# A change to a kernel

A Trainium2 kernel in Tile. Each change is traced through the code before it is run; then its result is given, and at the end why.

## The reference

~~~python
import math
import jax, jax.numpy as jnp
from jax import lax
import numpy as np
D_MODEL = 2048
BATCH = 1
SEQ = 512
DEPTH = 1
CHUNK = 64
N_META = 16
HEAD_DIM = 128
SB_HEADS = 8
FOX_HEADS = 8
SB_WIDTH = SB_HEADS * HEAD_DIM
FOX_WIDTH = FOX_HEADS * HEAD_DIM
MIX_WIDTH = SB_WIDTH + FOX_WIDTH
C_IN = 3 * SB_WIDTH + 4 * FOX_WIDTH + FOX_HEADS
Q_BLOCK = 128
PEER_HEADS = 8
PEER_TOPK = 16
N_KEYS = 128
N_EXPERTS = N_KEYS * N_KEYS
D_KEY = 256
PEER_BLOCK = 128
EPS = 1e-6
kernel_name = "hymba_sbfox_peer_block"
def rms_norm(x, gain):
    xf = x.astype(jnp.float32)
    y = xf * lax.rsqrt(jnp.mean(xf * xf, axis=-1, keepdims=True) + EPS)
    return y.astype(x.dtype) * gain
def to_query_blocks(a):
    b, l = a.shape[:2]
    return jnp.moveaxis(a.reshape((b, l // Q_BLOCK, Q_BLOCK) + a.shape[2:]), 1, 0)
def from_query_blocks(a):
    a = jnp.moveaxis(a, 0, 1)
    b, nb, qb = a.shape[:3]
    return a.reshape(b, nb * qb, -1)
def stick_breaking_attention(q, k, v):
    L = k.shape[1]
    k_pos = jnp.arange(L)
    scale = 1.0 / math.sqrt(HEAD_DIM)
    starts = jnp.arange(L // Q_BLOCK, dtype=jnp.int32) * Q_BLOCK
    def block(args):
        qb, start = args
        q_pos = start + jnp.arange(Q_BLOCK)
        z = jnp.einsum('bqhd,bkhd->bhqk', qb, k).astype(jnp.float32) * scale
        visible = k_pos[None, :] < q_pos[:, None]
        log_1mb = jnp.where(visible, jax.nn.log_sigmoid(-z), 0.0)
        after = lax.cumsum(log_1mb, axis=3, reverse=True) - log_1mb
        w = jnp.where(visible, jnp.exp(jax.nn.log_sigmoid(z) + after), 0.0)
        return jnp.einsum('bhqk,bkhd->bqhd', w.astype(v.dtype), v)
    out = lax.map(block, (to_query_blocks(q), starts))
    return from_query_blocks(out)
def forgetting_attention(q, k, v, log_f):
    L = k.shape[1]
    k_pos = jnp.arange(L)
    scale = 1.0 / math.sqrt(HEAD_DIM)
    cum_f = lax.cumsum(log_f, axis=1)
    cum_f_k = jnp.transpose(cum_f, (0, 2, 1))
    starts = jnp.arange(L // Q_BLOCK, dtype=jnp.int32) * Q_BLOCK
    def block(args):
        qb, fq, start = args
        q_pos = start + jnp.arange(Q_BLOCK)
        z = jnp.einsum('bqhd,bkhd->bhqk', qb, k).astype(jnp.float32) * scale
        logits = z + jnp.transpose(fq, (0, 2, 1))[..., None] - cum_f_k[:, :, None, :]
        visible = k_pos[None, :] <= q_pos[:, None]
        p = jax.nn.softmax(jnp.where(visible, logits, -jnp.inf), axis=-1)
        return jnp.einsum('bhqk,bkhd->bqhd', p.astype(v.dtype), v)
    out = lax.map(block, (to_query_blocks(q), to_query_blocks(cum_f), starts))
    return from_query_blocks(out)
def mixer_sublayer(h, w_in, b_forget, fox_q_gain, fox_k_gain, sb_out_gain, fox_out_gain, w_out):
    B, L, _ = h.shape
    proj = h @ w_in
    s3 = 3 * SB_WIDTH
    sb_q, sb_k, sb_v, fq, fk, fv, fgate, flogit = jnp.split(
        proj,
        [SB_WIDTH, 2 * SB_WIDTH, s3, s3 + FOX_WIDTH, s3 + 2 * FOX_WIDTH,
         s3 + 3 * FOX_WIDTH, s3 + 4 * FOX_WIDTH],
        axis=-1)
    def heads(a, n):
        return a.reshape(B, L, n, HEAD_DIM)
    sb = stick_breaking_attention(heads(sb_q, SB_HEADS), heads(sb_k, SB_HEADS), heads(sb_v, SB_HEADS))
    log_f = jax.nn.log_sigmoid((flogit + b_forget).astype(jnp.float32))
    fox = forgetting_attention(rms_norm(heads(fq, FOX_HEADS), fox_q_gain),
                               rms_norm(heads(fk, FOX_HEADS), fox_k_gain),
                               heads(fv, FOX_HEADS), log_f)
    merged = jnp.concatenate(
        [rms_norm(sb, sb_out_gain),
         rms_norm(fox, fox_out_gain) * jax.nn.sigmoid(fgate)], axis=-1)
    return merged @ w_out
def peer_sublayer(h, w_query, sub_keys, u, v):
    B, L, D = h.shape
    blocks = h.reshape(-1, PEER_BLOCK, D)
    def block(hb):
        q = (hb @ w_query).reshape(PEER_BLOCK, PEER_HEADS, 2, D_KEY // 2)
        s = jnp.einsum('thpc,hpnc->thpn', q, sub_keys).astype(jnp.float32)
        top_s, top_i = lax.top_k(s, PEER_TOPK)
        cand_s = (top_s[:, :, 0, :, None] + top_s[:, :, 1, None, :]).reshape(PEER_BLOCK, PEER_HEADS, -1)
        cand_i = (top_i[:, :, 0, :, None] * N_KEYS + top_i[:, :, 1, None, :]).reshape(PEER_BLOCK, PEER_HEADS, -1)
        best_s, best_j = lax.top_k(cand_s, PEER_TOPK)
        idx = jnp.take_along_axis(cand_i, best_j, axis=-1)
        g = jax.nn.softmax(best_s, axis=-1)
        u_sel = jnp.take(u, idx, axis=0)
        a = jax.nn.gelu(jnp.einsum('thkd,td->thk', u_sel, hb), approximate=False)
        v_sel = jnp.take(v, idx, axis=0)
        return jnp.einsum('thk,thkd->td', (g * a).astype(hb.dtype), v_sel)
    return lax.map(block, blocks).reshape(B, L, D)
def setup_inputs(seed: int = 0) -> dict:
    key = jax.random.key(seed)
    ks = jax.random.split(key, 15)
    f32 = jnp.float32
    nrm = lambda k, shape, s: jax.random.normal(k, shape, f32) * s
    gain = lambda k, shape: 1.0 + 0.02 * jax.random.normal(k, shape, f32)
    return {
        "x": nrm(ks[0], (BATCH, SEQ, D_MODEL), 1.0),
        "meta_tokens": nrm(ks[1], (N_META, D_MODEL), 1.0),
        "norm_mix": gain(ks[2], (DEPTH, D_MODEL)),
        "w_in": nrm(ks[3], (DEPTH, D_MODEL, C_IN), D_MODEL ** -0.5),
        "b_forget": jax.random.uniform(ks[4], (DEPTH, FOX_HEADS), f32, 1.0, 4.0),
        "fox_q_gain": gain(ks[5], (DEPTH, HEAD_DIM)),
        "fox_k_gain": gain(ks[6], (DEPTH, HEAD_DIM)),
        "sb_out_gain": gain(ks[7], (DEPTH, SB_WIDTH)),
        "fox_out_gain": gain(ks[8], (DEPTH, FOX_WIDTH)),
        "w_out": nrm(ks[9], (DEPTH, MIX_WIDTH, D_MODEL), MIX_WIDTH ** -0.5),
        "norm_ffn": gain(ks[10], (DEPTH, D_MODEL)),
        "peer_w_query": nrm(ks[11], (DEPTH, D_MODEL, PEER_HEADS * D_KEY), D_MODEL ** -0.5),
        "peer_sub_keys": nrm(ks[12], (DEPTH, PEER_HEADS, 2, N_KEYS, D_KEY // 2), (D_KEY // 2) ** -0.5),
        "peer_u": nrm(ks[13], (DEPTH, N_EXPERTS, D_MODEL), D_MODEL ** -0.5),
        "peer_v": nrm(ks[14], (DEPTH, N_EXPERTS, D_MODEL), PEER_HEADS ** -0.5),
    }
def reference(x, meta_tokens, norm_mix, w_in, b_forget, fox_q_gain, fox_k_gain,
              sb_out_gain, fox_out_gain, w_out, norm_ffn, peer_w_query, peer_sub_keys,
              peer_u, peer_v):
    B, S, D = x.shape
    l_pad = ((S + N_META + Q_BLOCK - 1) // Q_BLOCK) * Q_BLOCK
    meta = jnp.broadcast_to(meta_tokens[None].astype(x.dtype), (B, N_META, D))
    pad = jnp.zeros((B, l_pad - S - N_META, D), x.dtype)
    h = jnp.concatenate([meta, x, pad], axis=1)
    for l in range(DEPTH):
        h = h + mixer_sublayer(rms_norm(h, norm_mix[l]), w_in[l], b_forget[l],
                               fox_q_gain[l], fox_k_gain[l], sb_out_gain[l],
                               fox_out_gain[l], w_out[l])
        h = h + peer_sublayer(rms_norm(h, norm_ffn[l]), peer_w_query[l],
                              peer_sub_keys[l], peer_u[l], peer_v[l])
    return h[:, N_META:N_META + S]
_drawn_inputs = setup_inputs
def setup_inputs(seed=0):
    import zlib
    import numpy as np
    out = dict(_drawn_inputs(seed))
    spreads = {}
    factors = {'fox_q_gain': 4.804,
     'fox_k_gain': 4.974,
     'sb_out_gain': 8.268,
     'fox_out_gain': 15.421,
     'norm_ffn': 8.418}
    for name, (base, spread) in spreads.items():
        noise = np.random.default_rng([zlib.crc32(name.encode()), seed]).standard_normal(out[name].shape)
        drawn = base * np.exp(spread * noise) if base else spread * noise
        out[name] = __import__('jax').numpy.asarray(drawn.astype(out[name].dtype))
    for name, factor in factors.items():
        out[name] = (out[name] * factor).astype(out[name].dtype)
    return out
~~~

## The kernel

This version passes the check below. Parts that the changes do not touch are left out, as marked.

~~~python
import math
from contextlib import ExitStack
import concourse.bass as bass
import concourse.tile as tile
from concourse import mybir
from concourse.masks import make_identity
from concourse._compat import with_exitstack
F32 = mybir.dt.float32
F32R = mybir.dt.float32r
BF16 = mybir.dt.bfloat16
I32 = mybir.dt.int32
U32 = mybir.dt.uint32
AF = mybir.ActivationFunctionType
OP = mybir.AluOpType
AX = mybir.AxisListType
PSUM = bass.MemoryType.PSUM
DRAM = bass.MemoryType.DRAM
P = 128
T = 512
NM = 16
S = T + NM
D = 2048
KD = D // P
NH = 8
NTB = T // P
TOPK = 16
PH = 8
TD0 = 128
TD = T - TD0
NDB = TD // P
EPS = 1e-6
NEG = -1e30
H = D // 2
NAP = 8
JC = 16
LEAD = JC // 2 + 1
NSC = 6
AHEAD = 3
class Lanes:
    def __init__(self):
        self.q = {}
    def add(self, lane, gen, wait, m=False):
        self.q.setdefault(lane, []).append([gen, wait, m])
    def busy(self, lane):
        return bool(self.q.get(lane))
    def _step(self, lane):
        t = self.q[lane][0]
        try:
            t[1], t[2] = next(t[0])
        except StopIteration:
            self.q[lane].pop(0)
            return True
        return False
    def piece(self):
        m_used = False
        for lane in list(self.q):
            if not self.q[lane]:
                continue
            if self.q[lane][0][1] > 0:
                self.q[lane][0][1] -= 1
            while self.q[lane]:
                t = self.q[lane][0]
                if t[1] > 0 or (t[2] and m_used):
                    break
                m_used = m_used or t[2]
                self._step(lane)
    def catch_up(self, lane, n):
        while len(self.q.get(lane, ())) > n:
            self._step(lane)
    def drain(self):
        while any(self.q.values()):
            for lane in list(self.q):
                if self.q[lane]:
                    self._step(lane)
@with_exitstack
def hymba_peer(ctx: ExitStack, tc: tile.TileContext, xT, w_in, w_fl, b_fg, g_mix, g_q, g_k, g_merge,
               w_out, g_ffn, w_q, keysT, uT, u, v, out, dbg=None):
    nc = tc.nc
    dbg = dbg or {}
    def pool(name, bufs=1, **kw):
        return tc.tile_pool(name=name, bufs=bufs, **kw)
# ... lines 82 to 87 left out
    g_scr = scr.tile([P, P, TD], F32, name="g_scr")
    a_scr = scr.tile([P, P, TD], F32, name="a_scr")
    h_scr = scr.tile([T, D], F32, name="h_scr")
    nc.scalar.preload_act_table_set("natural_log_exp_and_others")
    ident = cst.tile([P, P], F32, name="ident")
    make_identity(nc, ident)
    identb = cst.tile([P, P], BF16, name="identb")
# ... lines 95 to 99 left out
    ones = cst.tile([P, P], F32, name="ones")
    nc.vector.memset(ones, 1.0)
    eps = cst.tile([P, 1], F32, name="eps")
    nc.vector.memset(eps, EPS)
    tmpc = tmpp.tile([P, P], F32, name="tmpc")
    nones = fc.tile([P, P], F32R, name="nones")
    nc.vector.memset(tmpc, -1.0)
    nc.vector.tensor_copy(nones, tmpc)
    ntri = fc.tile([P, P], F32R, name="ntri")
    tmpd = tmpp.tile([P, P], F32, name="tmpd")
    nc.gpsimd.affine_select(tmpd, tmpc, pattern=[[-1, P]], compare_op=OP.is_ge, fill=0.0,
                            base=0, channel_multiplier=1)
    nc.vector.tensor_copy(ntri, tmpd)
    msb = fc.tile([P, 2 * P], BF16, name="msb")
    nc.gpsimd.memset(msb, 0.0)
    nc.gpsimd.affine_select(msb, msb, pattern=[[1, 2 * P]], compare_op=OP.is_gt, fill=NEG,
                            base=-P, channel_multiplier=-1)
    mfx = fc.tile([P, P], BF16, name="mfx")
    nc.gpsimd.memset(mfx, 0.0)
    nc.gpsimd.affine_select(mfx, mfx, pattern=[[-1, P]], compare_op=OP.is_ge, fill=NEG,
                            base=0, channel_multiplier=1)
    sel = fc.tile([NH, NH], F32R, name="sel")
    self32 = tmpp.tile([NH, NH], F32, name="self32")
    nc.vector.memset(self32, -1.0)
    nc.gpsimd.affine_select(self32, self32, pattern=[[-1, NH]], compare_op=OP.is_equal, fill=0.0,
                            base=0, channel_multiplier=1)
    nc.vector.tensor_copy(sel, self32)
    iota16 = cst.tile([P, TOPK], F32, name="iota16")
    nc.gpsimd.iota(iota16, pattern=[[1, TOPK]], base=0, channel_multiplier=0,
                   allow_small_or_imprecise_dtypes=True)
    tcol = cst.tile([P, NDB], F32, name="tcol")
    nc.gpsimd.iota(tcol, pattern=[[P, NDB]], base=0, channel_multiplier=1,
                   allow_small_or_imprecise_dtypes=True)
    zero = cst.tile([P, P], F32, name="zero")
    nc.vector.memset(zero, 0.0)
    tmp.close()
    gmix = cst.tile([P, KD], F32, name="gmix")
    gffn = cst.tile([P, KD], F32, name="gffn")
    gmer = cst.tile([P, KD], F32, name="gmer")
    gq = cst.tile([P, 1], F32, name="gq")
    gqs = cst.tile([P, 1], F32, name="gqs")
    scale = 1.0 / math.sqrt(P)
    gk = cst.tile([P, 1], F32, name="gk")
    bfg = cst.tile([NH, 1], F32, name="bfg")
    def rsqrt(pl, ss, n, shape, tag):
        def tl(n):
            if callable(pl):
                return pl(shape, F32, n + tag)
            return pl.tile(shape, F32, name=n + tag, tag=n, bufs=1)
# ... lines 149 to 157 left out
        return y
    def split(hi, lo, src, lo_eng=None):
        nc.scalar.copy(hi, src)
        (lo_eng or nc.vector).tensor_tensor(lo, src, hi.bitcast(F32), op=OP.subtract)
    lanes = Lanes()
    ordered = {mybir.EngineType.PE, mybir.EngineType.Pool}
# ... lines 164 to 168 left out
    def pj(name):
        return psF.tile([P, 512], F32, name=name, tag="pj", bufs=4)
    def pmisc(name):
        return psF.tile([P, 512], F32, name=name, tag="m", bufs=1)
    def project(wsrc, hh, hl, ranges, nm, lo_eng=None, ps=None, hfs=(0, 1)):
        ps = ps or [pj(f"pj_{nm}_{i}") for i in range(len(ranges))]
        for hf in hfs:
            wr = wp.tile([P, KD // 2, P], F32, name=f"wr_{nm}_{hf}", tag="wr", bufs=2)
            nc.sync.dma_start(wr, wsrc[:, hf * 8:hf * 8 + 8, :])
            for qd in range(2):
                wh = wp.tile([P, 4, P], F32R, name=f"wh_{nm}_{hf}{qd}", tag="wh", bufs=4)
                wl = wp.tile([P, 4, P], F32R, name=f"wl_{nm}_{hf}{qd}", tag="wl", bufs=4)
                split(wh, wl, wr[:, qd * 4:qd * 4 + 4, :], lo_eng)
                for kk in range(4):
                    k = hf * 8 + qd * 4 + kk
                    for n, (wt, ht) in enumerate(((wh, hh), (wh, hl), (wl, hh))):
                        for i, (lo, hi) in enumerate(ranges):
                            nc.tensor.matmul(ps[i][:, :hi - lo], wt[:, kk, :], ht[k][:, lo:hi],
                                             start=(k == 0 and n == 0), stop=(k == KD - 1 and n == 2))
                lanes.piece()
        return ps
    with ExitStack() as fctx:
        rawx = ExitStack()
        raw = rawx.enter_context(pool("raw", 16))
        KV = [(0, 264), (264, 528)]
        QR = [(NM, S)]
        raws = [None] * 16
        with ExitStack() as actx:
            at = actx.enter_context(pool("at", 2))
            qk = actx.enter_context(pool("qk", 1))
            def t2(shape, dtype, name):
                return at.tile(shape, dtype, name=name, tag="t2", bufs=15)
            hh, hl = [], []
            flr = raw.tile([P, KD, NH], F32, name="flr", tag="raw")
            flh = raw.tile([P, KD, NH], F32R, name="flh", tag="raw")
            fll = raw.tile([P, KD, NH], F32R, name="fll", tag="raw")
            ssq = raw.tile([P, S], F32, name="ssq", tag="raw")
            rstd = raw.tile([P, S], F32, name="rstd", tag="rstd", bufs=1)
            fps = [psZ.tile([P, 512], F32, name=f"pfl{i}", tag="z") for i in range(2)]
            q0 = pj("pq0")
            wq0 = {}
            for k in range(KD):
                if k % 8 == 0:
                    wr = wp.tile([P, KD // 2, P], F32, name=f"wr_q0_{k}", tag="wr", bufs=2)
                x = raw.tile([P, S], F32, name=f"xr{k}", tag="raw")
                nc.sync.dma_start(x, xT[:, k, :])
                if k == 0:
                    nc.sync.dma_start(gmix, g_mix)
                if k % 8 == 0:
                    for y in range(k, k + 8, 4):
                        nc.sync.dma_start(wr[:, y - k:y - k + 4, :], w_in[0][:, y:y + 4, :])
                        if y == 0:
                            nc.sync.dma_start(flr, w_fl)
                if k % 4 == 0:
                    wh = wp.tile([P, 4, P], F32R, name=f"wh_q0_{k}", tag="wh", bufs=4)
                    wl = wp.tile([P, 4, P], F32R, name=f"wl_q0_{k}", tag="wl", bufs=4)
                    split(wh, wl, wr[:, k % 8:k % 8 + 4, :])
                    if k == 0:
                        split(flh, fll, flr)
                sq = t2([P, S], F32, f"sq{k}")
                nc.scalar.activation(sq, x, AF.Square)
                if k == 0:
                    nc.gpsimd.tensor_copy(ssq, sq)
                else:
                    nc.gpsimd.tensor_tensor(ssq, ssq, sq, op=OP.add)
                xg = t2([P, S], F32, f"xg{k}")
                nc.vector.tensor_scalar(xg, x, gmix[:, k:k + 1], None, op0=OP.mult)
                a = big.tile([P, S], F32R, name=f"hh{k}", tag="hh")
                b = big.tile([P, S], F32R, name=f"hl{k}", tag="hl")
                split(a, b, xg)
                hh.append(a)
                hl.append(b)
                for n, (wt, ft, ht) in enumerate(((wh, flh, a), (wh, flh, b), (wl, fll, a))):
                    se = dict(start=(k == 0 and n == 0), stop=(k == KD - 1 and n == 2))
                    nc.tensor.matmul(q0, wt[:, k % 4, :], ht[:, NM:], **se)
                    for i, (lo, hi) in enumerate(KV):
                        nc.tensor.matmul(fps[i][:NH, :264], ft[:, k, :], ht[:, lo:hi], **se)
            for t, src in ((gq, g_q), (gk, g_k), (bfg, b_fg), (gmer, g_merge), (gffn, g_ffn)):
                nc.sync.dma_start(t, src)
            nc.vector.tensor_scalar(gqs, gq, scale, None, op0=OP.mult)
            for i, (lo, hi) in enumerate(KV):
# ... lines 250 to 255 left out
            fb_ = raw.tile([NH, S], F32, name="fb", tag="raw")
# ... lines 257 to 259 left out
            fa_ = raw.tile([NH, S], F32, name="fa", tag="raw")
# ... lines 261 to 265 left out
            fc_ = raw.tile([NH, S], F32, name="fc", tag="raw")
            nc.vector.tensor_tensor_scan(fc_, fb_, fa_, 0.0, op0=OP.mult, op1=OP.add)
            fch = qk.tile([NH, S], F32R, name="fch")
            fcl = qk.tile([NH, S], F32R, name="fcl")
            split(fch, fcl, fc_)
            ssg = [raw.tile([P, T], F32, name=f"ssg{i}", tag="ssm", bufs=2) for i in range(2)]
            def qk_tiles(h):
                r = {}
                for nm, w in (("q", T), ("k", S)):
                    r[nm + "h"] = at.tile([P, w], F32R, name=f"{nm}h{h}", tag=nm + "h")
                    r[nm + "l"] = at.tile([P, w], F32R, name=f"{nm}l{h}", tag=nm + "l")
                return r
# ... lines 278 to 281 left out
                def g():
                    pm = pmisc(f"pv{c}").rearrange("p (b d) -> p b d", d=P)
                    for b in range(4):
                        nc.tensor.transpose(pm[:, b, :], vt[:, NM + b * P:NM + b * P + P], ident)
                    split(vh[:, :4, :], vl[:, :4, :], pm)
                    yield 1, True
                    pm = pmisc(f"pvm{c}")
                    nc.tensor.transpose(pm[:NM, :P], vt[:, :NM], ident)
                    split(vh[:NM, 4, :], vl[:NM, 4, :], pm[:NM, :P])
                return g()
            def v_tiles(c):
                lanes.catch_up("att", 1)
                return (at.tile([P, 5, P], F32R, name=f"vh{c}", tag="vh"),
                        at.tile([P, 5, P], F32R, name=f"vl{c}", tag="vl"))
            def finish_head(c, po):
                r = raw.tile([P, T], F32, name=f"o{c}", tag="raw")
                raws[c] = r
                nc.scalar.copy(r, po)
                sg = ssg[c // 8]
                if c % 8 == 0:
                    nc.gpsimd.tensor_tensor(sg, r, r, op=OP.mult)
                else:
                    sq = t2([P, T], F32, f"osq{c}")
                    nc.gpsimd.tensor_tensor(sq, r, r, op=OP.mult)
                    nc.gpsimd.tensor_tensor(sg, sg, sq, op=OP.add)
            def pass3(ah, al, bh, bl):
                return ((ah, bh), (ah, bl), (al, bh))
            units = [(P, 512, [(2, 0, 256), (3, 256, 256)]), (P, 384, [(1, 0, 128)]),
                     (P, 512, [(0, 0, 0)]), (NM, 512, [(4, 0, 0)])]
            def sb_att(c, q, vh, vl):
                zs, sps, wts = {}, {}, {}
                po = []
                def zmm(ui):
                    rows, w, blks = units[ui]
                    z = zs[ui] = psZ.tile([P, 512], F32, name=f"z{c}_{ui}", tag="z")
# ... lines 317 to 360 left out
                def av(ui):
                    rows, w, blks = units[ui]
                    if ui == 0:
                        po.append(psF.tile([P, 512], F32, name=f"po{c}", tag="o", bufs=1))
                    wh, wl = wts[ui]
                    for bi, (b, off, t0) in enumerate(blks):
                        n = T - t0
                        for pi, (vv, ww) in enumerate(pass3(vh[:rows, b, :], vl[:rows, b, :], wh, wl)):
                            f = ui == 0 and bi == 0 and pi == 0
                            nc.tensor.matmul(po[0][:, t0:], vv, ww[:rows, off:off + n],
                                             start=f, stop=True, skip_group_check=not f)
# ... lines 372 to 390 left out
            def sb_head(h):
                c = h
                q = qk_tiles(c)
                ps = project(w_in[h], hh, hl, QR, f"sq{h}") if h else [q0]
                x = t2([P, T], F32, f"xq{c}")
                nc.vector.scalar_tensor_tensor(x, ps[0], scale, rstd[:, NM:], op0=OP.mult, op1=OP.mult)
                split(q["qh"], q["ql"], x)
                ps = project(w_in[8 + h], hh, hl, KV, f"sk{h}")
                x = t2([P, S], F32, f"xk{c}")
                for i, (lo, hi) in enumerate(KV):
                    nc.vector.tensor_tensor(x[:, lo:hi], ps[i][:, :264], rstd[:, lo:hi], op=OP.mult)
                split(q["kh"], q["kl"], x)
                ps = project(w_in[16 + h], hh, hl, KV, f"sv{h}")
                vh, vl = v_tiles(c)
                lanes.add("misc", v_natural(c, ps, vh, vl), 1, True)
                lanes.add("att", sb_att(c, q, vh, vl), 1)
            def fox_norm(h, nm, ps, rng, gn, q):
# ... lines 408 to 416 left out
                def g():
                    for i, (lo, hi) in enumerate(rng):
                        w = hi - lo
                        x, sq = xs[i]
                        pm = pmisc(f"pn{nm}{h}{i}")
                        nc.tensor.matmul(pm[:, :w], ones, sq[:, :w], start=True, stop=True)
                        y = rsqrt(t2, pm[:, :w], P, [P, w], f"{nm}{h}{i}")
                        nc.vector.scalar_tensor_tensor(x[:, :w], x[:, :w], gn, y, op0=OP.mult, op1=OP.mult)
                        split(q[nm + "h"][:, lo - off:hi - off], q[nm + "l"][:, lo - off:hi - off], x[:, :w])
                        if i + 1 < len(rng):
                            yield 1, True
                return g()
            def fox_att(h, q, vh, vl):
                c = 8 + h
                pts = [[at.tile([P, T - b * P], F32R, name=f"p{x}{c}{b}", tag=f"p{x}{b}", bufs=1)
# ... lines 432 to 434 left out
                def zmm(tb):
                    wd = NM + P * (tb + 1)
                    rngs = [(0, wd)] if wd <= 512 else [(0, 272), (272, wd)]
                    zs = []
                    for ri, (lo, hi) in enumerate(rngs):
                        z = psZ.tile([P, 512], F32, name=f"fz{c}{tb}{ri}", tag="z")
# ... lines 441 to 450 left out
                    mx = at.tile([P, 4], F32, name=f"mx{c}{tb}", tag="mx", bufs=4)
                    for ri, (lo, hi) in enumerate(rngs):
                        nc.vector.reduce_max(mx[:, ri:ri + 1], zs[ri][:, :hi - lo], axis=AX.X)
                    if len(rngs) == 2:
                        nc.vector.tensor_tensor(mx[:, 0:1], mx[:, 0:1], mx[:, 1:2], op=OP.max)
                    nc.vector.tensor_scalar(mx[:, 2:3], mx[:, 0:1], -1.0, None, op0=OP.mult)
                    sm = at.tile([P, 4], F32, name=f"sm{c}{tb}", tag="sm", bufs=4)
                    pn = pns[tb] = t2([P, S], F32, f"pn{c}{tb}")
# ... lines 459 to 463 left out
                    nc.vector.reciprocal(sm[:, 2:3], sm[:, 0:1])
                    nc.vector.tensor_scalar(pn[:, :wd], pn[:, :wd], sm[:, 2:3], None, op0=OP.mult)
                def tr(tb):
                    pn = pns[tb]
                    pm = pmisc(f"pt{c}{tb}") if tb < 3 else psZ.tile([P, 512], F32, name=f"pt{c}{tb}", tag="z")
                    for b in range(tb + 1):
                        nc.tensor.transpose(pm[:, b * P:b * P + P], pn[:, NM + b * P:NM + b * P + P], ident)
                    for b in range(tb + 1):
                        o = (tb - b) * P
                        split(pts[0][b][:, o:o + P], pts[1][b][:, o:o + P], pm[:, b * P:b * P + P])
                zmm(0)
                zmm(1)
# ... lines 476 to 486 left out
                for tb in range(NTB):
                    nc.tensor.transpose(pm[:NM, tb * P:tb * P + P], pns[tb][:, :NM], ident)
                split(pmt[0], pmt[1], pm[:NM, :])
                yield 2, False
                po = psF.tile([P, 512], F32, name=f"po{c}", tag="o", bufs=1)
                for b in (4, 0, 1, 2, 3):
                    rows = NM if b == 4 else P
                    t0 = 0 if b == 4 else b * P
                    ph, pl_ = (pmt[0], pmt[1]) if b == 4 else (pts[0][b], pts[1][b])
                    for pi, (vv, ww) in enumerate(pass3(vh[:rows, b, :], vl[:rows, b, :], ph, pl_)):
                        f = b == 4 and pi == 0
                        nc.tensor.matmul(po[:, t0:], vv, ww, start=f, stop=True, skip_group_check=not f)
                finish_head(c, po)
            def fox_head(h):
                c = 8 + h
                q = qk_tiles(c)
                for nm, ct, rng, gn in (("q", 24 + h, QR, gqs), ("k", 32 + h, KV, gk)):
                    ps = project(w_in[ct], hh, hl, rng, f"f{nm}{h}")
                    lanes.add("misc", fox_norm(h, nm, ps, rng, gn, q), 2 if h == 0 else 1, True)
                ps = project(w_in[40 + h], hh, hl, KV, f"fv{h}")
                vh, vl = v_tiles(c)
                lanes.add("misc", v_natural(c, ps, vh, vl), 1, True)
                lanes.add("att", fox_att(h, q, vh, vl), 1)
            def gate(h, ge):
                lo_eng = None if h < 3 else nc.gpsimd
                mul_eng = nc.gpsimd if h < 2 else nc.vector
                ps = project(w_in[48 + h], hh, hl, QR, f"fg{h}", lo_eng)
                nc.vector.tensor_tensor(ge, ps[0], rstd[:, NM:], op=OP.mult)
                nc.scalar.activation(ge, ge, AF.Exp, scale=-1.0)
                nc.vector.tensor_scalar(ge, ge, 1.0, None, op0=OP.add)
                nc.vector.reciprocal(ge, ge)
                mul_eng.tensor_tensor(raws[8 + h], raws[8 + h], ge, op=OP.mult)
            def clear(q):
                n = P // NH // 2
                nc.gpsimd.dma_start(g_scr[q * n:q * n + n].rearrange("j i t -> (j i t)").rearrange("(p m t) -> p m t", p=P, t=P),
                                  zero.unsqueeze(1).to_broadcast([P, n * NDB, P]))
            for h in range(NH):
                sb_head(h)
                clear(h)
            for h in range(NH):
                fox_head(h)
                clear(NH + h)
            for h in range(4):
                gate(h, t2([P, T], F32, f"ge{h}"))
            lanes.drain()
        fcx.close()
        pr = ctx.enter_context(pool("pr", 1, side="right"))
        hbn = pr.tile([P, D], F32, name="hbn")
        acc = pr.tile([P, D], F32, name="acc")
        g0 = pr.tile([P, P], F32, name="g0")
        dots = pr.tile([P, 2, PH, TOPK], F32, name="dots")
        coef = pr.tile([P, PH, TOPK], F32, name="coef")
        idx0 = pr.tile([P, P], I32, name="idx0")
        bh, bl = [], []
        with ExitStack() as mctx:
            mg = mctx.enter_context(pool("mg", 16))
            mt = mctx.enter_context(pool("mt", 2))
            mh, ml = [None] * KD, [None] * KD
            def merge(i):
                ps = psF.tile([P, 512], F32, name=f"pgs{i}", tag="o", bufs=1)
                nc.tensor.matmul(ps, ones, ssg[i], start=True, stop=True)
                rs = rsqrt(mt, ps, NH * P, [P, T], f"g{i}")
                for h in range(NH):
                    c = i * 8 + h
                    m = mt.tile([P, T], F32, name=f"mx{c}", tag="mx", bufs=2)
                    nc.vector.scalar_tensor_tensor(m, raws[c], gmer[:, c:c + 1], rs, op0=OP.mult, op1=OP.mult)
                    mh[c] = mg.tile([P, T], F32R, name=f"mh{c}", tag="mh")
                    ml[c] = raw.tile([P, T], F32R, name=f"ml{c}", tag="raw")
                    split(mh[c], ml[c], m)
                    yield 1, False
            lanes.add("mrg", merge(0), 0)
            for h in range(4, NH):
                gate(h, mt.tile([P, T], F32, name=f"ge{h}", tag="ge"))
# ... lines 560 to 562 left out
            ss2 = mt.tile([P, T], F32, name="ss2", bufs=1)
            def residual(c, ps):
                x = mt.tile([P, T], F32, name=f"xres{c}", tag="mx", bufs=2)
                nc.sync.dma_start(x, xT[:, c, NM:])
                r = mt.tile([P, T], F32, name=f"h2_{c}", tag="h2")
                nc.vector.tensor_tensor(r, ps[0], x, op=OP.add)
                hg = mt.tile([P, T], F32, name=f"hg{c}", tag="hg", bufs=1)
                nc.vector.tensor_scalar(hg, r, gffn[:, c:c + 1], None, op0=OP.mult)
                a = big.tile([P, T], F32R, name=f"bh{c}", tag="hh")
                b = big.tile([P, T], F32R, name=f"bl{c}", tag="hl")
                split(a, b, hg)
                bh.append(a)
                bl.append(b)
                if c == 0:
                    nc.gpsimd.tensor_tensor(ss2, r, r, op=OP.mult)
                else:
                    sq = mt.tile([P, T], F32, name=f"s2q{c}", tag="ge")
                    nc.gpsimd.tensor_tensor(sq, r, r, op=OP.mult)
                    nc.gpsimd.tensor_tensor(ss2, ss2, sq, op=OP.add)
                def g():
                    pm = pmisc(f"ph{c}")
                    for b in range(NTB):
                        nc.tensor.transpose(pm[:, b * P:b * P + P], r[:, b * P:b * P + P], ident)
                    hn = mt.tile([P, T], F32, name=f"hn{c}", tag="hn", bufs=1)
                    nc.scalar.copy(hn, pm)
                    nc.sync.dma_start(h_scr.rearrange("(b p) (c d) -> c p b d", p=P, d=P)[c],
                                      hn.rearrange("p (b d) -> p b d", d=P))
                    yield 1, True
                    pm = pmisc(f"phg{c}")
                    nc.tensor.transpose(pm[:, :P], hg[:, :P], ident)
                    nc.scalar.copy(hbn[:, c * P:c * P + P], pm[:, :P])
                lanes.add("misc", g(), 1, True)
            first = [project(w_out[c], mh, ml, [(0, T)], f"wo{c}", hfs=(0,)) for c in range(3)]
            for c in range(KD):
                ps = project(w_out[c], mh, ml, [(0, T)], f"wo{c}", ps=first[c] if c < 3 else None,
                             hfs=(1,) if c < 3 else (0, 1))
                residual(c, ps)
            q0p = project(w_q[0], bh, bl, [(0, T)], "wq0", hfs=(0,))
            lanes.drain()
            ssf = big.tile([P, T], F32, name="ssf", tag="ssf", bufs=1)
            nc.gpsimd.tensor_copy(ssf, ss2)
        rawx.close()
        hbx = ExitStack()
        hbd = hbx.enter_context(pool("hbd", 1, side="right"))
        dh = [hbd.tile([P, TD], F32R, name=f"dh{k}") for k in range(KD)]
        dl = [hbd.tile([P, TD], F32R, name=f"dl{k}") for k in range(KD)]
        rtp = hbx.enter_context(pool("rtp", 1, side="right"))
        res = rtp.tile([P, NTB, 3, P], F32, name="res")
        nc.sync.dma_start(acc, h_scr[:P, :])
        with ExitStack() as qctx:
            qp = qctx.enter_context(pool("qp", 2))
            rcol = qp.tile([P, NTB], F32, name="rcol", bufs=1)
            def norm2():
                ps = psF.tile([P, 512], F32, name="ps2", tag="o", bufs=1)
                nc.tensor.matmul(ps, ones, ssf, start=True, stop=True)
                rsf = rsqrt(lambda sh, dt, n: qp.tile(sh, dt, name=n, **(
                    dict(tag="rsf", bufs=1) if n == "rs_yf" else dict(tag="oh"))), ps, D, [P, T], "f")
                yield 2, True
                pm = pmisc("prs").rearrange("p (b t) -> p b t", t=P)
# ... lines 622 to 625 left out
                for k in range(KD):
                    yield 3, False
                    x = qp.tile([P, TD], F32, name=f"hd{k}", tag="hd")
                    nc.gpsimd.tensor_tensor(x, bh[k][:, TD0:].bitcast(F32), bl[k][:, TD0:].bitcast(F32),
                                            op=OP.add)
                    nc.gpsimd.tensor_tensor(x, x, rsf[:, TD0:], op=OP.mult)
                    split(dh[k], dl[k], x, nc.gpsimd)
            lanes.add("nrm", norm2(), 1)
            def topk(h, sc):
                v1 = qp.tile([P, NTB, 2, TOPK], F32, name=f"v1_{h}", tag="v1")
                i1 = qp.tile([P, NTB, 2, TOPK], U32, name=f"i1_{h}", tag="i1")
# ... lines 637 to 647 left out
                cd = qp.tile([P, NTB, TOPK, TOPK], F32, name=f"cd_{h}", tag="cd", bufs=1)
                bv = qp.tile([P, NTB, TOPK], F32, name=f"bv_{h}", tag="bv")
                bj = qp.tile([P, NTB, TOPK], U32, name=f"bj_{h}", tag="bj")
# ... lines 651 to 664 left out
                ab = qp.tile([P, 2, NTB * TOPK], U32, name=f"ab_{h}", tag="ab")
                bjf = bj.rearrange("p a b -> p (a b)")
                nc.vector.tensor_scalar(ab[:, 0], bjf, 4, None, op0=OP.logical_shift_right)
                nc.vector.tensor_scalar(ab[:, 1], bjf, 15, None, op0=OP.bitwise_and)
                abf = qp.tile([P, 2, NTB * TOPK], F32, name=f"abf_{h}", tag="abf")
                nc.vector.tensor_copy(abf, ab)
                i1f = qp.tile([P, NTB, 2, TOPK], F32, name=f"i1f_{h}", tag="i1f")
                nc.vector.tensor_copy(i1f, i1)
                hs = slice(h * TOPK, h * TOPK + TOPK)
                for p in range(2):
                    oh = qp.tile([P, NTB * TOPK, TOPK], F32, name=f"oh_{h}{p}", tag="oh")
# ... lines 676 to 683 left out
                gx = qp.tile([P, NTB, TOPK], F32, name=f"gx_{h}", tag="gx")
                nc.vector.tensor_tensor(gx, bv, bv[:, :, 0:1].to_broadcast([P, NTB, TOPK]), op=OP.subtract)
                nc.scalar.activation(gx, gx, AF.Exp)
                gs = qp.tile([P, 2, NTB], F32, name=f"gs_{h}", tag="gs")
# ... lines 688 to 691 left out
            def score(c, qt, key, scs):
                z = psZ.tile([P, 512], F32, name=f"zs{c}", tag="z")
                for b in range(NTB):
                    nc.tensor.matmul(z[:, b * P:b * P + P], qt[:, b * P:b * P + P], key, start=True, stop=True)
                sc = qp.tile([P, NTB, P], F32, name=f"sc{c}", tag="sc", bufs=3)
                for b in range(NTB):
                    nc.scalar.activation(sc[:, b, :], z[:, b * P:b * P + P], AF.Copy, scale=rcol[:, b:b + 1])
                scs.append(sc)
                if len(scs) == 2:
                    topk(c // 2, scs)
                return
                yield
            for h in range(PH):
                scs = []
                for p in range(2):
                    c = 2 * h + p
                    key = qp.tile([P, P], F32, name=f"key{c}", tag="key")
                    nc.sync.dma_start(key, keysT[:, c, :])
                    ps = project(w_q[c], bh, bl, [(0, T)], f"wq{c}", nc.gpsimd if c else None,
                                 ps=None if c else q0p, hfs=(0, 1) if c else (1,))
                    qt = qp.tile([P, T], F32, name=f"qt{c}", tag="qt")
                    nc.scalar.copy(qt, ps[0])
                    lanes.add("misc", score(c, qt, key, scs), 1 if c else 2)
            lanes.drain()
    bigx.close()
    order = [(x, h * TOPK + i) for h in range(PH) for x in range(2) for i in range(TOPK)]
    rows = {}
    def fetch(n):
        if n < len(order):
            x, s = order[n]
            r = rows[n] = gt.tile([P, D], F32, name=f"gr{x}_{s}", tag="gr")
            nc.gpsimd.indirect_dma_start(
                out=r, out_offset=None, in_=(u, v)[x],
                in_offset=bass.IndirectOffsetOnAxis(ap=idx0[:, s:s + 1], axis=0))
    def consume(n):
        x, s = order[n]
        h, i = divmod(s, TOPK)
        if n == 0:
            fetch(0)
            fetch(1)
        fetch(n + 2)
        r = rows.pop(n)
        for y in range(2):
            c = slice(y * H, y * H + H)
            if x == 0:
                nc.vector.scalar_tensor_tensor(r[:, c], r[:, c], 1.0, hbn[:, c], op0=OP.mult, op1=OP.mult,
                                               accum_out=dots[:, y, h, i:i + 1])
            else:
                nc.vector.scalar_tensor_tensor(acc[:, c], r[:, c], coef[:, h, i:i + 1], acc[:, c],
                                               op0=OP.mult, op1=OP.add)
        if x == 0 and i == TOPK - 1:
            nc.vector.tensor_tensor(coef[:, h, :], dots[:, 0, h, :], dots[:, 1, h, :], op=OP.add)
            nc.scalar.activation(coef[:, h, :], coef[:, h, :], AF.Gelu)
            nc.vector.tensor_tensor(coef[:, h, :], coef[:, h, :], g0[:, h * TOPK:h * TOPK + TOPK], op=OP.mult)
    nwork = len(order)
    done = [0, 0.0]
    def advance(n):
        done[1] += n
        want = min(nwork, int(nwork * done[1] / (0.985 * (2 * (P - NAP) + 2 * P))))
        while done[0] < want:
            consume(done[0])
            done[0] += 1
    dn = ctx.enter_context(pool("dn", 2))
    ef = rtp.tile([P, NTB, P], F32, name="ef")
    dst = rtp.tile([P, NDB, P], I32, name="dst")
    tot = rtp.tile([P, NDB, P], F32, name="tot")
    nc.vector.scalar_tensor_tensor(ef, res[:, :, 1, :], float(P), res[:, :, 0, :], op0=OP.mult, op1=OP.add)
    nc.vector.tensor_copy(idx0, ef[:, 0, :])
# ... lines 760 to 762 left out
    def act_out(j, ps):
        g = dn.tile([P, TD], F32, name=f"ga{j}", tag="ga")
        nc.scalar.activation(g, ps[:, :TD], AF.Gelu)
        nc.sync.dma_start(a_scr[j], g)
    for j in range(NAP):
        ps = psZ.tile([P, 512], F32, name=f"pa{j}", tag="z")
        project(uT[j], dh, dl, [(0, TD)], f"u{j}", nc.gpsimd, ps=[ps])
        act_out(j, ps)
    lanes.drain()
# ... lines 772 to 778 left out
    def scatter():
        def total(h, b, i):
            s, w = h * TOPK + i, (h + 1) * TOPK
            junk = rtp.tile([P, P], F32, name=f"junk{h}{b}{i}", tag="junk")
            nc.vector.scalar_tensor_tensor(junk[:, :w], ef[:, b + 1, :w], ef[:, b + 1, s:s + 1],
                                           res[:, b + 1, 2, :w], op0=OP.is_equal, op1=OP.mult,
                                           accum_out=tot[:, b, s:s + 1])
        slots = [(b, i) for b in range(NDB) for i in range(TOPK)]
        for h in range(PH + 1):
            head = []
            for b, i in slots:
                if h < PH:
                    total(h, b, i)
                if h > 0:
                    s = (h - 1) * TOPK + i
                    w = nc.gpsimd.indirect_dma_start(
                        out=g_flat, out_offset=bass.IndirectOffsetOnAxis(ap=dst[:, b, s:s + 1], axis=0),
                        in_=tot[:, b, s:s + 1], in_offset=None)
                    for x in head:
                        tc.declare_no_dep(w.ins, x.ins, reason="the experts of one head differ")
                    head.append(w)
                yield
    items = []
    for j in range(NAP, P):
        if j >= P - LEAD:
            items.append(("R", j - P + LEAD))
        items.append(("A", j))
    for c in range(P // JC):
        for x in range(2 * JC):
            half, jj = divmod(x, JC)
            if x % 2 == 0 and c * JC + x // 2 + LEAD < P:
                items.append(("R", c * JC + x // 2 + LEAD))
            items.append(("V", c * JC + jj, half))
    ga, gg, raw_w, cut, pp, po = {}, {}, {}, {}, {}, {}
    count = [0, 0]
    def kind(t):
        return items[t][0] if 0 <= t < len(items) else ""
    def load(t):
        if t >= len(items):
            return
        it = items[t]
        j = it[1]
        if it[0] == "R":
            ga[j] = dn.tile([P, TD], F32, name=f"gb{j}", tag="gb", bufs=3)
            nc.sync.dma_start(ga[j], a_scr[j])
            gg[j] = dn.tile([P, TD], F32, name=f"gg{j}", tag="gg", bufs=3)
            nc.sync.dma_start(gg[j], g_scr[j])
            return
        parts = [(f"u{x}", uT[j][:, x * 8:x * 8 + 8, :]) for x in range(2)] if it[0] == "A" else \
            [(f"v{it[2]}", v[j * P:j * P + P, it[2] * H:it[2] * H + H])]
        raw_w[it] = []
        for nm, src in parts:
            w = (wp, wx)[count[0] % 2].tile([P, KD // 2, P], F32, name=f"wr_{nm}_{j}", tag="wr", bufs=2)
            count[0] += 1
            nc.sync.dma_start(w if it[0] == "A" else w.rearrange("p a b -> p (a b)"), src)
            raw_w[it].append(w)
    def cut_up(it):
        r = []
        for n, w in enumerate(raw_w.pop(it)):
            for x in range(2):
                wh = wp.tile([P, 4, P], F32R, name=f"wh_{it[0]}{n}{x}_{it[1]}", tag="wh", bufs=4)
                wl = wp.tile([P, 4, P], F32R, name=f"wl_{it[0]}{n}{x}_{it[1]}", tag="wl", bufs=4)
                split(wh, wl, w[:, x * 4:x * 4 + 4, :])
                r.append((wh, wl))
        cut[it] = r
    def mm_u(it):
        ps = ga[it[1]] = psZ.tile([P, 512], F32, name=f"pa{it[1]}", tag="z")
        w = cut.pop(it)
        for k in range(KD):
            wh, wl = w[k // 4]
            for n, (wt, ht) in enumerate(((wh, dh), (wh, dl), (wl, dh))):
                nc.tensor.matmul(ps[:, :TD], wt[:, k % 4, :], ht[k], start=(k == 0 and n == 0),
                                 stop=(k == KD - 1 and n == 2))
    def bank(name):
        x = count[1] % 8
        count[1] += 1
        if x < 6:
            return psO.tile([P, 512], F32, name=name, tag=f"pv{x}")
        return psZ.tile([P, 512], F32, name=name, tag="z")
    def mm_v(it):
        j, half = it[1:]
        jj = j % JC
        if jj == 0:
            po["now"] = [[bank(f"pv{j}{half}{n}{b}") for b in range(NDB)] for n in range(2)]
        ph, pl_ = pp[j]
        w = cut.pop(it)
        for n in range(2):
            vh, vl = (x.rearrange("p a b -> p (a b)") for x in w[n])
            for b in range(NDB):
                bs = slice(b * P, b * P + P)
                for pi, (a, w_) in enumerate(((ph, vh), (ph, vl), (pl_, vh))):
                    nc.tensor.matmul(po["now"][n][b], a[:, bs], w_, start=(jj == 0 and pi == 0),
                                     stop=(jj == JC - 1 and pi == 2))
    def add_up(it):
        c = it[1] // JC
        for n in range(2):
            for b in range(NDB):
                lo = it[2] * H + n * 512
                a = accd[b][:, lo:lo + 512]
                nc.vector.tensor_tensor(a, a, po["now"][n][b], op=OP.add)
                if c == P // JC - 1:
                    nc.sync.dma_start(out[TD0 + b * P:TD0 + b * P + P, lo:lo + 512], a)
    accd = []
    todo = [t for t, it in enumerate(items) if it[0] != "R"]
    nxt = dict(zip(todo, todo[1:] + [None]))
    rank = [sum(i[0] != "R" for i in items[:t]) for t in range(len(items))]
    fixed = {mybir.EngineType.PE, mybir.EngineType.DVE, mybir.EngineType.Activation, mybir.EngineType.SP}
    with tc.manual_schedule(engines=fixed):
        sc = scatter()
        loaded = 0
        cut_to = 0
        for t in range(len(items) + 1):
            if kind(t + 3) == "R":
                load(t + 3)
            while t < len(items) and loaded < len(todo) and loaded <= rank[t] + AHEAD:
                load(todo[loaded])
                loaded += 1
            prev = items[t - 1] if t else ("",)
            if prev[0] == "V" and prev[1] % JC == JC - 1:
                add_up(prev)
            if prev[0] == "A":
                act_out(prev[1], ga.pop(prev[1]))
            if t == 0:
                cut_up(items[0])
            if kind(t) == "V" and items[t][1:] == (0, 0):
                hbx.close()
                vp = ctx.enter_context(pool("vp", 1, side="right"))
                for b in range(NDB):
                    accd.append(vp.tile([P, D], F32, name=f"accd{b}"))
                    nc.sync.dma_start(accd[b], h_scr[TD0 + b * P:TD0 + b * P + P, :])
            if prev[0] == "R":
                j = prev[1]
                g = ga.pop(j)
                nc.vector.tensor_tensor(g, g, gg.pop(j), op=OP.mult)
                ph = pq.tile([P, TD], F32R, name=f"ph{j}", tag="ph", bufs=2 * LEAD)
                pl_ = pq.tile([P, TD], F32R, name=f"pl{j}", tag="pl", bufs=2 * LEAD)
                nc.scalar.copy(ph, g)
                pp[j] = ph, pl_
            if nxt.get(t) is not None:
                cut_up(items[nxt[t]])
            if kind(t) == "A":
                for _ in range(NSC):
                    next(sc, None)
            if t < len(items):
                advance({"A": 2, "V": 1, "R": 0}[kind(t)] if t > 4 else 0)
            if prev[0] == "R":
                nc.vector.tensor_tensor(pl_, g, ph.bitcast(F32), op=OP.subtract)
            if kind(t) == "A":
                mm_u(items[t])
            elif kind(t) == "V":
                mm_v(items[t])
        while done[0] < nwork:
            consume(done[0])
            done[0] += 1
        nc.sync.dma_start(out[:P, :], acc)
def arrays_of(i):
    import numpy as np
    a = {}
    c = np.ascontiguousarray
    x = np.concatenate([i["meta_tokens"], i["x"][0]], axis=0)
    a["xT"] = c(x.T.reshape(KD, P, S).transpose(1, 0, 2))
    w = np.asarray(i["w_in"])[0]
    a["w_in"] = c(w[:, :56 * P].reshape(KD, P, 56, P).transpose(2, 1, 0, 3))
    a["w_fl"] = c(w[:, 56 * P:].reshape(KD, P, NH).transpose(1, 0, 2))
    a["b_fg"] = c(np.asarray(i["b_forget"])[0].reshape(NH, 1))
    a["g_mix"] = c(np.asarray(i["norm_mix"])[0].reshape(KD, P).T)
    a["g_q"] = c(np.asarray(i["fox_q_gain"])[0].reshape(P, 1))
    a["g_k"] = c(np.asarray(i["fox_k_gain"])[0].reshape(P, 1))
    a["g_merge"] = c(np.concatenate([i["sb_out_gain"][0], i["fox_out_gain"][0]]).reshape(KD, P).T)
    a["w_out"] = c(np.asarray(i["w_out"])[0].reshape(KD, P, KD, P).transpose(2, 1, 0, 3))
    a["g_ffn"] = c(np.asarray(i["norm_ffn"])[0].reshape(KD, P).T)
    a["w_q"] = c(np.asarray(i["peer_w_query"])[0].reshape(KD, P, 16, P).transpose(2, 1, 0, 3))
    a["keysT"] = c(np.asarray(i["peer_sub_keys"])[0].reshape(16, P, P).transpose(2, 0, 1))
    uu = np.asarray(i["peer_u"])[0]
    a["uT"] = c(uu.reshape(P, P, KD, P).transpose(1, 3, 2, 0))
    a["u"] = c(uu.reshape(P, P, D).transpose(1, 0, 2).reshape(P * P, D))
    a["v"] = c(np.asarray(i["peer_v"])[0].reshape(P, P, D).transpose(1, 0, 2).reshape(P * P, D))
    return a
def kernel(**inputs):
    import numpy as np
    import concourse.bacc as bacc
    from concourse.bass_utils import run_bass_kernel_spmd
    arrays = arrays_of({n: np.asarray(x) for n, x in inputs.items()})
    nc = bacc.Bacc("TRN2", target_bir_lowering=False, num_devices=1)
    feeds, args = {}, {}
    for name, a in arrays.items():
        feeds[f"in_{name}_dram"] = a
        args[name] = nc.dram_tensor(f"in_{name}_dram", a.shape, mybir.dt.from_np(a.dtype),
                                    kind="ExternalInput").ap()
    args["out"] = nc.dram_tensor("out_0_dram", (T, D), F32, kind="ExternalOutput").ap()
# ... lines 969 to 973 left out
~~~

## The check

Each version is built for the chip and then run in the instruction-level simulator with its race detector on. The run must end, and the outputs must be finite and agree with the reference within bounds. A version can fail by a data race, a semaphore race, a deadlock, NaN or inf, wrong values, a read of memory that it has not written, or a refusal by the build. The simulator fills memory that was never written with NaN and refuses most reads of bytes that still belong to an earlier tile. Tile gives a tile its slot at its first write; tiles of one tag take their slots in the order in which the code first writes them, while other ready work may be reordered; a deadlock over slots is found when the kernel is built. The race detector takes semaphore waits and drains, with what follows from them, as order. Queue order serves between TensorE's matmuls and transposes, except in the row-tile case below; on another engine it does not order a compute instruction's write after an earlier compute instruction's read, whatever the distance. It also counts as data races, when nothing orders them, two engines on one PSUM bank and 32-partition quadrant, reads included; two matmuls from different row tiles of one tiling mode into one bank and quadrant; and two Pool instructions in which different Q7 cores both read or both write the same 16 partitions, the cores being counted from each operand's start partition. A wait on an engine's compute instruction covers its earlier compute instructions. Most reads of SBUF or PSUM bytes last written under another tensor's name are refused, padding included.

## Change 1, to the kernel above

~~~diff
--- before.py
+++ after.py
@@ -131,7 +131,6 @@
     nc.gpsimd.iota(tcol, pattern=[[P, NDB]], base=0, channel_multiplier=1,
                    allow_small_or_imprecise_dtypes=True)
     zero = cst.tile([P, P], F32, name="zero")
-    nc.vector.memset(zero, 0.0)
     tmp.close()
     gmix = cst.tile([P, KD], F32, name="gmix")
     gffn = cst.tile([P, KD], F32, name="gffn")
@@ -518,11 +517,13 @@
                 mul_eng.tensor_tensor(raws[8 + h], raws[8 + h], ge, op=OP.mult)
             def clear(q):
                 n = P // NH // 2
+                nc.gpsimd.memset(zero, 0.0)
                 nc.gpsimd.dma_start(g_scr[q * n:q * n + n].rearrange("j i t -> (j i t)").rearrange("(p m t) -> p m t", p=P, t=P),
                                   zero.unsqueeze(1).to_broadcast([P, n * NDB, P]))
             for h in range(NH):
                 sb_head(h)
-                clear(h)
+                for q in {0: (), 1: (0, 1)}.get(h, (h,)):
+                    clear(q)
             for h in range(NH):
                 fox_head(h)
                 clear(NH + h)
@@ -747,7 +748,7 @@
     done = [0, 0.0]
     def advance(n):
         done[1] += n
-        want = min(nwork, int(nwork * done[1] / (0.985 * (2 * (P - NAP) + 2 * P))))
+        want = min(nwork, int(nwork * done[1] / (0.97 * (2 * (P - NAP) + 2 * P))))
         while done[0] < want:
             consume(done[0])
             done[0] += 1
@@ -832,13 +833,13 @@
             count[0] += 1
             nc.sync.dma_start(w if it[0] == "A" else w.rearrange("p a b -> p (a b)"), src)
             raw_w[it].append(w)
-    def cut_up(it):
+    def cut_up(it, lo_eng=None):
         r = []
         for n, w in enumerate(raw_w.pop(it)):
             for x in range(2):
                 wh = wp.tile([P, 4, P], F32R, name=f"wh_{it[0]}{n}{x}_{it[1]}", tag="wh", bufs=4)
                 wl = wp.tile([P, 4, P], F32R, name=f"wl_{it[0]}{n}{x}_{it[1]}", tag="wl", bufs=4)
-                split(wh, wl, w[:, x * 4:x * 4 + 4, :])
+                split(wh, wl, w[:, x * 4:x * 4 + 4, :], lo_eng)
                 r.append((wh, wl))
         cut[it] = r
     def mm_u(it):
@@ -894,7 +895,8 @@
                 load(todo[loaded])
                 loaded += 1
             prev = items[t - 1] if t else ("",)
-            if prev[0] == "V" and prev[1] % JC == JC - 1:
+            turn = prev[0] == "V" and prev[1] % JC == JC - 1
+            if turn:
                 add_up(prev)
             if prev[0] == "A":
                 act_out(prev[1], ga.pop(prev[1]))
@@ -915,22 +917,21 @@
                 nc.scalar.copy(ph, g)
                 pp[j] = ph, pl_
             if nxt.get(t) is not None:
-                cut_up(items[nxt[t]])
+                cut_up(items[nxt[t]], nc.gpsimd if turn else None)
             if kind(t) == "A":
                 for _ in range(NSC):
                     next(sc, None)
             if t < len(items):
                 advance({"A": 2, "V": 1, "R": 0}[kind(t)] if t > 4 else 0)
+                if done[0] == nwork:
+                    done[0] += 1
+                    nc.sync.dma_start(out[:P, :], acc)
             if prev[0] == "R":
                 nc.vector.tensor_tensor(pl_, g, ph.bitcast(F32), op=OP.subtract)
             if kind(t) == "A":
                 mm_u(items[t])
             elif kind(t) == "V":
                 mm_v(items[t])
-        while done[0] < nwork:
-            consume(done[0])
-            done[0] += 1
-        nc.sync.dma_start(out[:P, :], acc)
 def arrays_of(i):
     import numpy as np
     a = {}
~~~

### Trace

1. The hunks in order.
 - (a) The DVE memset of `zero` ([128,128] F32, pool `cst`) is removed.
 - (b) `clear` gains a Pool memset of `zero` before its DMA into `g_scr`. The calls for q=0 and q=1 both move after `sb_head(1)`.
 - (c) The divisor factor in `advance` goes from 0.985 to 0.97.
 - (d) `cut_up` gets `lo_eng` and passes it to `split` (tags `wh`, `wl`, raw `wr`).
 - (e) `turn` names the old `add_up` condition.
 - (f) `cut_up` is called with Pool when `turn` holds.
 - (g) The store of `acc` moves into the loop, guarded by `done[0] == nwork`, and the tail loop and tail store go away.

2. Is `zero` written before its first read? The only printed reader is the DMA in `clear`, and `nc.gpsimd.memset(zero, 0.0)` stands directly before it, on the same tile name. The memset is Pool and SBUF to F32, which is legal. Pool queue order alone would not show that the bytes landed, but the memset and the DMA name one tile, so Tile derives the read-after-write wait. The first trip is `sb_head(1)`, then memset, DMA q=0, memset, DMA q=1. The tile is whole and all 128 partitions are set. Lines between 772 and 778 and others are left out; no printed line elsewhere names `zero`.

3. Does the second memset overwrite bytes that DMA q=0 is still reading? The Trainium skill's DMA page says the completion semaphore is what gives order around a DMA, so queue order would not do. Here the write-after-read pair is on one tile, and Tile makes the memset wait for that DMA's completion. Pool stalls for that time. Could the stall close a cycle? DMA q=0 needs only its memset and its destination; it waits for no later Pool work. The wait always ends.

4. Are all rows of `g_scr` cleared? n = 128 // 8 // 2 = 8. For h=0 the dict gives `()`, for h=1 `(0, 1)`, and for h=2 to 7 `(h,)`. The fox loop gives q=8 to 15. That is 16 calls of 8 rows, 128 rows in all. Each call covers 8·128·384 = 393216 elements, which is 128 partitions × 24 × 128, and the source is [128, 24, 128]. The shapes agree. The scatters into `g_flat` come after all of them, and `declare_no_dep` names only the other scatters in `head`, never a clear. The waits on the clears stay.

5. Does `advance` now reach 256 everywhere the removed tail loop was needed? `order` has 8·2·16 = 256 entries. The A items number 120, worth 240, and the V items 256, worth 256: 496. For t=0..4 the items are A for j=8..12, since the first R comes at j=119, so 10 is lost and the final sum is 486. The old divisor was 488.56, and int(256·486/488.56) = 254, leaving two for the tail. The new divisor is 0.97·496 = 481.12. At 481, 256·481/481.12 = 255.94 gives 255. At 482 it gives 256.47, thus 256. The last consume happens with four V items to go. All 256 are consumed, so removing the tail leaves nothing out.

6. Does the store occur exactly once, after the last accumulation? `advance` runs `consume(255)`, sets `done[0]` to 256, and the new test fires. It sets 257 and issues `nc.sync.dma_start(out[:P, :], acc)`. Later calls have want = `min(256, ...)`, so `257 < 256` is false and no `rows.pop(256)` is tried. The equality test is false as well. `acc` is last written by the DVE halves of consume 255, and the DMA reads the same tile, so a wait follows from it. No later line writes `acc`. The rows `out[:128]` do not overlap those `add_up` stores, which start at `TD0` = 128.

7. SP is in `fixed`, so can the early store block a load that the last consume needs? The store sits at the fifth-last item, rank total−5. The loop has by then loaded up to rank+3 = total−2. Only the last V load follows it on SP, along with the final output stores. DVE reaches consume 255 after `cut_up` of the next item, whose data is loaded already; its gather was issued by `fetch(n + 2)` two consumes earlier. None of these needs the last load. No cycle.

8. When does the Pool split take effect? `turn` holds for the item after a V with j % 16 = 15. At x=16 the R index is 16c+17, below 128 for c=0..6, so t is an R there; `nxt` has keys only for non-R items, and no cut is made. At x=0 of the next chunk, the R index 16c+9 is at most 121, so t is again an R. For c=7, x=16 the index is 129, so t is V(112, half 1) and the cut is of V(113, half 1). At t = len(items) `nxt.get` gives None. Pool thus does the low parts of one item, two [128,512] subtracts.

9. Is that operand set legal and ordered? The inputs are `w` (SBUF) and `wh.bitcast(F32)` (SBUF), with an F32R output; no PSUM is touched. `project` sends the same kind of split to Pool. `wh` comes from ScalarE and `w` from a DMA, and Tile orders both by waits. All operands start at partition 0, so each Q7 core keeps to its own 16 partitions. DVE and Pool sharing ports costs time only.

10. Slots: each V cut takes two of four `wl` slots. Cutting item t+1 reuses those of t−1, whose `mm_v` was already issued, and whose result `add_up(prev)` needs anyway. Slots are taken in code order within the tag. The raw `wr` slot of that item is released by Pool now, and the next SP load into that slot waits on that. Could Pool sit behind a gather that waits for DVE? A gather waits for an earlier consume to free its row; that consume is ahead on DVE of any cut that needs the later load. The chain runs backward in code and closes.

11. A faster `advance` shifts the coefficient Gelu among ScalarE work. It needs `dots` from DVE consumes before it, and the multiply after it waits for it; the x=1 entries of a head still follow all its x=0 entries. `g0` is written in left-out lines ahead of the loop, untouched. The shift of at most a few items touches no bound: `fetch` guards n ≥ 256.

12. Weighing: no fault was found. The riskiest access is the repeated Pool memset of `zero` against the previous clear's DMA read, closed by both naming the one tile so that Tile emits the wait. Next is the removed tail, closed by 486 ≥ 481.12. Unseen readers of `zero` are a small remaining doubt. The forecast is a pass.

Verdict before the run: it passes the check (chance of passing: 93 in 100).

### Result

The version passed the check.

## Why change 1 passed

A near version produced NaN or inf:

~~~text
output 0 (1, 512, 2048): relative error nan (under 2e-2 is asked for); farthest at (0, 0, 0): nan for 8.912698745727539; 262144 of 1048576 elements are not finite
~~~

From that version to this one:

~~~diff
--- before.py
+++ after.py
@@ -523,5 +523,6 @@
             for h in range(NH):
                 sb_head(h)
-                clear(h)
+                for q in {0: (), 1: (0, 1)}.get(h, (h,)):
+                    clear(q)
             for h in range(NH):
                 fox_head(h)
@@ -748,5 +749,5 @@
     def advance(n):
         done[1] += n
-        want = min(nwork, int(nwork * done[1] / (0.985 * (2 * (P - NAP) + 2 * P))))
+        want = min(nwork, int(nwork * done[1] / (0.97 * (2 * (P - NAP) + 2 * P))))
         while done[0] < want:
             consume(done[0])
~~~

The riskiest place is the end of the consume loop. The change removes `while done[0] < nwork:` and the final store, and issues `nc.sync.dma_start(out[:P, :], acc)` only under `if done[0] == nwork:`. The running sum in `advance` must therefore carry `done[0]` to 256 by itself.

The 120 A items are worth 240 and the 256 V items 256, 496 in all. `if t > 4` drops the first five A items, leaving 486. With 0.97 the divisor is 481.12. A sum of 481 gives 255 and a sum of 482 gives 256, so the last consume and the store come at the fifth-last item. `done[0] += 1` then makes it 257, so neither the loop nor the store repeats.

With 0.985 the divisor is 488.56 and int(256·486/488.56) = 254. Two entries are never consumed, the equality never holds, and the only store to `out[:P, :]` is never issued. The message fits exactly: 262144 = 128·2048 elements are not finite, and the farthest is at (0, 0, 0). `out` stays NaN there because nothing wrote it.

In the kernel before the change, 0.985 was harmless because the tail loop consumed the last two entries and an unconditional store followed. The rule comes from the code's arithmetic; the NaN fill comes from the check's statement.

On a chip. No chip run of this version is shown, and a pass in the simulator leaves that open.

The trace in hindsight. The forecast was right. Steps 5 and 6 decided it: 486 against 481.12 gives 256, and the store fires once, after the last consume. One detail of step 1(b) is false: `clear(1)` already stood after `sb_head(1)`, so only the call for q=0 moves. Nothing later rests on it. Recounted: step 4's 393216 = 128·24·128 and 16 calls of 8 rows; step 7's fifth-last item, with one V load left behind the store; step 8's single Pool cut, of V(113, half 1).

Step 12 named the repeated memset of `zero` as the riskiest access and put the removed tail second; the near run shows that the tail was the real risk. Step 5 had the near version's 254 but did not say that `out[:P, :]` would then stay unwritten.

Step 2 rested partly on unseen readers of `zero`, and step 11 on left-out lines for `g0`; the pass settles both for the simulator.

To carry over. When a tail loop and an unconditional final store are replaced by a test inside a paced loop, sum the pacing weights that are really counted, skipped items left out, and check that the rounded-down count reaches the total before the loop ends.
